# A change to a kernel

A Trainium2 kernel in raw Bass. Each change is traced through the code before it is run; then its result is given, and at the end why.

## The inputs

From the reference program:

~~~python
D_MODEL = 2048
BATCH = 1
SEQ = 256
DEPTH = 1
A_HEADS = 16
A_KV_HEADS = 4
A_HEAD_DIM = 64
A_GROUP = A_HEADS // A_KV_HEADS
WINDOW = 128
A_BLOCK = 128
A_Q_WIDTH = A_HEADS * A_HEAD_DIM
A_KV_WIDTH = A_KV_HEADS * A_HEAD_DIM
N_BUCKETS = 32
MAX_DISTANCE = 128
B_HEADS = 4
B_KEY_DIM = 128
B_VAL_DIM = 256
B_QK_WIDTH = B_HEADS * B_KEY_DIM
B_V_WIDTH = B_HEADS * B_VAL_DIM
B_GATE_RANK = 16
B_GATE_TAU = 16.0
B_CHUNK = 64
D_FF = -(-(8 * D_MODEL) // (3 * 256)) * 256
EPS = 1e-6
NEG_INF = -1e30
IN_SPLITS = (A_Q_WIDTH, A_KV_WIDTH, A_KV_WIDTH,
             B_QK_WIDTH, B_QK_WIDTH, B_V_WIDTH, B_GATE_RANK, B_V_WIDTH,
             D_MODEL, D_MODEL)
IN_WIDTH = sum(IN_SPLITS)
CHUNK = 64
Q_BLOCK = 128
ROPE_THETA = 500000.0
N_MEM = 256
MLA_HEADS = 8
MLA_NOPE = 128
MLA_ROPE = 64
MLA_V = 128
MLA_Q_LORA = 512
MLA_KV_LORA = 256
DSA_HEADS = 8
DSA_HEAD_DIM = 128
DSA_ROT = DSA_HEAD_DIM // 4
IDX_HEADS = 16
IDX_DIM = 64
IDX_ROT = IDX_DIM // 4
TOPK_MAX = 256
X_HEADS = 4
def setup_inputs(seed=0):
    out = dict(first_inputs(seed))
    for name, value in second_inputs(seed + 1).items():
        if name != "x":
            out[name + "_2"] = value
    return out
def setup_inputs(seed=0):
    import zlib
    import numpy as np
    out = dict(_drawn_inputs(seed))
    spreads = {}
    factors = {'sinks': 4.952,
     'gla_norm_g': 3.458,
     'g_cq_2': 8.0,
     'g_ckv_2': 8.0,
     'g_cross_2': 8.0,
     'g_mem_2': 8.0,
     'g_mlp_2': 9.563,
     'g_final_2': 7.934}
    for name, (base, spread) in spreads.items():
        noise = np.random.default_rng([zlib.crc32(name.encode()), seed]).standard_normal(out[name].shape)
        drawn = base * np.exp(spread * noise) if base else spread * noise
        out[name] = __import__('jax').numpy.asarray(drawn.astype(out[name].dtype))
    for name, factor in factors.items():
        out[name] = (out[name] * factor).astype(out[name].dtype)
    return out
~~~

## The kernel

This version passes the check below. Parts that the changes do not touch are left out, as marked.

~~~python
from contextlib import ExitStack
import numpy as np
import concourse.bass as bass
from concourse import mybir
F32 = mybir.dt.float32
F32R = mybir.dt.float32r
I32 = mybir.dt.int32
ALU = mybir.AluOpType
ACT = mybir.ActivationFunctionType
X = mybir.AxisListType.X
P = 128
SEQ, D = 256, 2048
NT = SEQ // P
DC = D // P
EPS = 1e-6
NEG = -1e30
RING = 4
LEAD = RING - 1
CK = 2
COLS = 512
A_HEADS, A_KV, A_DIM = 16, 4, 64
G_HEADS, G_KEY, G_VAL, G_RANK, CHUNK = 4, 128, 256, 16, 64
M_HEADS, M_NOPE, M_ROPE, M_VAL = 8, 128, 64, 128
S_HEADS, S_DIM, S_ROT = 8, 128, 32
I_HEADS, I_DIM, I_ROT = 16, 64, 16
TOPK = 64
TWO_PI = 2 * np.pi
TWO_PI_PARTS = (6.28125, float(np.float16(TWO_PI - 6.28125)), float(TWO_PI - 6.28125 - float(np.float16(TWO_PI - 6.28125))))
PI_BELOW = float(np.nextafter(np.float32(np.pi), np.float32(0)))
ROUND = 1.5 * 2.0 ** 23
C_HEADS, C_DIM = 4, 128
D_FF1, D_FF2 = 5632, 8192
IN1_GLOW = 3 * COLS + 4 * COLS
IN1_OBG = IN1_GLOW + G_RANK
IN1_GA = IN1_OBG + G_HEADS * G_VAL
IN1_GB = IN1_GA + D
IN2_CQ, IN2_CKV, IN2_QD = 0, 512, 832
IN2_QI = IN2_QD + 3 * S_HEADS * S_DIM
IN2_KI = IN2_QI + I_HEADS * I_DIM
C_IDENT, C_TRI, C_REST, C_CAUSAL, C_ZERO, C_CMASK, C_IND, C_FREQ, C_HOT = 0, 128, 256, 384, 512, 640, 768, 770, 802
C_BIASW = 384
C_END = C_HOT + C_BIASW
def constants():
    c = np.zeros((P, C_END), np.float32)
    s, t = np.arange(P)[:, None], np.arange(P)[None, :]
    same = s // CHUNK == t // CHUNK
    c[:, C_IDENT:C_IDENT + P] = s == t
    c[:, C_TRI:C_TRI + P] = (same & (s <= t)) / 16.0
    c[:, C_REST:C_REST + P] = (same & (s > t)) / 16.0
    c[:, C_CAUSAL:C_CAUSAL + P] = same & (s <= t)
    c[:, C_CMASK:C_CMASK + P] = np.where(t // CHUNK <= s // CHUNK, 0.0, NEG)
    c[:, C_IND:C_IND + 2] = (s // CHUNK == np.arange(2)[None]) / 16.0
    half = M_ROPE // 2
    c[:, C_FREQ:C_FREQ + half] = (500000.0 ** (-np.arange(half) / half)).astype(np.float32)
    dist = 255 - np.arange(C_BIASW)
    d = np.maximum(dist, 0)
    large = 16 + (np.log(np.maximum(d, 1).astype(np.float32) / 16) / np.float32(np.log(8.0)) * 16).astype(np.int32)
    bucket = np.where(d < 16, d, np.minimum(large, 31))
    seen = (dist >= 0) & (dist < 128)
    for m in range(C_BIASW):
        if seen[m]:
            c[bucket[m], C_HOT + m] = 1.0
        else:
            c[32, C_HOT + m] = NEG
    return c
TRANSPOSES = {
}
def xp(name, src, col, width, n, dst, idx, mode):
    TRANSPOSES[name] = (src, col, width, n, dst, idx, mode)
for j in range(4):
    xp(f"mem{j}", "mem", 512 * j, 128, 4, "memT", 4 * j, "gain")
    xp(f"u{j}", "u", 512 * j, 128, 4, "xT", 4 * j, "split")
    xp(f"aq{j}", "qkva", 256 * j, 64, 4, "aqT", 4 * j, "act" if j % 2 else "dve")
    xp(f"merged{j}", "merged", 512 * j, 128, 4, "xT", 4 * j, "split")
xp("ak", "qkva", 1024, 64, 4, "akT", 0, "act")
for j in range(2):
    xp(f"ya{j}", "qkva", 512 * j, 128, 4, "yT", 4 * j, "split")
    xp(f"yb{j}", "gla", 512 * j, 128, 4, "yT", 8 + 4 * j, "split")
xp("glow", "glow", 0, 16, 1, "glowT", 0, "dve")
# ... lines 80 to 97 left out
for name, src, i0 in (("hid0", "hb0", 0), ("glu6", "hb0", 20), ("glu5", "hb0", 16), ("relu6", "hb1", 20),
                      ("relu4", "hb1", 12)):
    xp(name, src, 0, 128, 4, "hT", i0, "split")
xp("co", "cqo", 0, 128, 4, "coT", 0, "split")
def attention_groups():
    groups = []
    for kind, heads in (("A", A_HEADS), ("M", M_HEADS), ("S", S_HEADS), ("C", C_HEADS)):
        for t in range(NT):
            for h in range(0, heads, 2):
                groups.append((kind, t, h, SEQ if t or kind == "C" else P))
    return groups
GROUPS = attention_groups()
GROUP0 = {k: [g[0] for g in GROUPS].index(k) for k in "AMSC"}
NGROUPS = {k: sum(g[0] == k for g in GROUPS) for k in "AMSC"}
def attention_slots(kind):
    a, n = GROUP0[kind], NGROUPS[kind]
    slots = []
    for j in range(n + 2):
        slot = [("scores", a + j)] if j < n else []
        if 0 <= j - 1 < n:
            slot.append(("probs_T", a + j - 1))
        if 0 <= j - 2 < n:
            slot.append(("output", a + j - 2))
        slots.append(slot)
    return slots
NORM_OF = {"w_k_cross_2": 0, "w_v_cross_2": 0, "w_in": 1, "w_ffn_gate": 2, "w_ffn_up": 2, "w_in_2": 4, "w_q_cross_2": 5,
           "w_up_2": 6}
def make_block(w, k0, kc, c0, n, lhs, l0, evac, arg=0, needs=()):
    return dict(w=w, k0=k0, kc=kc, c0=c0, n=n, lhs=lhs, l0=l0, evac=evac, arg=arg, needs=needs, norm=NORM_OF.get(w))
def tiles_in(b):
    return -(-b["kc"] // CK)
def block_steps(*args, **kw):
    b = make_block(*args, **kw)
    return [("tile", b, k) for k in range(tiles_in(b))] + [("evac", b, (0, 1))]
def both(name):
    return [("T", name, t) for t in range(NT)]
def weave(dense, slots, every):
    out, slots, n = [], list(slots), 0
    for s in dense:
        out.append(s)
        if s[0] == "tile":
            n += 1
            if n % every == 0 and slots:
                out += slots.pop(0)
    for s in slots:
        out += s
    return out
def pieces_of_norm(n, j, ts=(0, 1)):
    return [s for t in ts for s in (("ssq", n, j, t), ("gained", n, j, t))]
def after_tiles(steps, placed):
    return [x for s in steps for x in [s] + (placed.get(s[2], []) if s[0] == "tile" else [])]
def into_norm(n, blocks, turns):
    out = []
    for j, b in enumerate(blocks):
        if b is None:
            continue
        steps = [("tile", b, k) for k in range(tiles_in(b))] + [("evac", b, (0, 1))]
        out += after_tiles(steps, {k: both(f"u{i}") for (jj, k), i in turns.items() if jj == j}) + pieces_of_norm(n, j)
    return out
def out_of_norm(n, first, whole=None):
    tiles = [("tile", first, k) for k in range(whole or tiles_in(first))]
    return after_tiles(tiles, {0: [("rstd", n, 0), ("rstd", n, 1)], 2: both("u3")}) + (
        [] if whole else [("evac", first, (0, 1))])
U_NEEDS = ("u0", "u1", "u2", "u3")
def schedule():
    S = []
    mem_k = make_block("w_k_cross_2", 0, DC, 0, 512, "memT", 0, "ckv", 0, ("mem0", "mem1", "mem2", "mem3"))
    S += [("gain_T",)]
    for t in range(NT):
        T = [("T", f"mem{j}", t) for j in range(4)]
# ... lines 168 to 280 left out
def hidden_needs(name, n):
    return (None,) * (n - 1) + (name,)
UNIT_STEPS = ("T", "probs_T", "bias_row", "gate_z", "gate_sum", "gate_rest", "gate_decay", "state", "gla_att",
# ... lines 284 to 289 left out
        kind = s[0]
        at = dict(c, nth=seen.get(kind, 0))
        seen[kind] = at["nth"] + 1
        if kind in ("tile", "part"):
# ... lines 294 to 324 left out
        elif kind in ("rstd", "c_norm", "gla_norm"):
# ... lines 326 to 330 left out
        elif kind in UNIT_STEPS:
# ... lines 332 to 343 left out
        elif kind in ("swiglu_up", "relu2_up"):
# ... lines 345 to 363 left out
def build(nc, t_in, out):
    SCHEDULE, TILES, LAST_UNIT, SHAPES = schedule()
    ctx = ExitStack()
    with ctx:
        def sem(name):
            return ctx.enter_context(nc.semaphore(name))
        base = (nc.sbuf_base + 63) // 64 * 64
        top = [base]
        def put(name, shape, dt=F32, at=None):
            size = 4 * int(np.prod(shape[1:]))
            off = top[0] if at is None else at
            if at is None:
                top[0] += (size + 63) // 64 * 64
            assert off + size <= nc.sbuf_usable_end, (name, off + size - nc.sbuf_usable_end)
            return nc.alloc_sbuf_tensor_at(name, shape, dt, offset=off)
# ... lines 379 to 388 left out
        ARENA = top[0]
        K = 1024
        def arena(name, shape, at, dt=F32):
            return put(name, shape, dt, at=ARENA + int(at * K))
# ... lines 393 to 400 left out
        SH = 52
# ... lines 402 to 405 left out
        bias = arena("bias", [P, A_HEADS, SEQ], SH)
# ... lines 407 to 428 left out
        brow = arena("brow", [A_HEADS, C_BIASW], SH + 46)
# ... lines 430 to 456 left out
        SM = 92
# ... lines 458 to 461 left out
        pos_i = arena("pos_i", [P, NT], 104.25, I32)
        ang = arena("ang", [P, 4, NT, 32], 100)
        ckv = arena("ckv", [P, 2, NT, 512], 0)
        ckT = arena("ckT", [P, C_HEADS, SEQ], 8)
        cqo = arena("cqo", [P, NT, 512], 12)
        cqT = arena("cqT", [P, C_HEADS, SEQ], 16)
        coT = (arena("coT_hi", [P, 4, SEQ], 20, F32R), arena("coT_lo", [P, 4, SEQ], 24, F32R))
        acc = [[ctx.enter_context(nc.psum_tensor(f"acc{p}{t}", [P, 512], F32)) for t in range(NT)] for p in range(2)]
        bank = [ctx.enter_context(nc.psum_tensor(f"unit{i}", [P, 512], F32)) for i in range(2)]
        psS = ctx.enter_context(nc.psum_tensor("psS", [P, 2, 256], F32))
        psO = ctx.enter_context(nc.psum_tensor("psO", [P, 2, 256], F32))
        keep_kv = nc.dram_tensor("keep_kv", [2, SEQ, 512], F32, kind="Internal")
        keep_bias = nc.dram_tensor("keep_bias", [A_HEADS, P, C_BIASW], F32, kind="Internal")
        w_landed = [sem(f"w_landed{i}") for i in range(RING)]
        hi_split = sem("hi_split")
        lo_split = sem("lo_split")
        tile_done = sem("tile_done")
        acc0_done = sem("acc0_done")
        acc_free = [[sem(f"acc{p}{t}_free") for t in range(NT)] for p in range(2)]
        unit_done = sem("unit_done")
        unit_hi = sem("unit_hi")
        unit_free = [sem(f"unit{i}_free") for i in range(2)]
        sc_done = sem("scores_done")
        sc_read = sem("scores_read")
        max_done = sem("max_done")
        exp_done = sem("exp_done")
        out_acc = sem("attention_out_acc")
        out_done = sem("attention_out_done")
        ident_in, const_in = sem("ident_in"), sem("const_in")
        mem0_in = [sem(f"mem0_in{j}") for j in range(4)]
        mem1_in = sem("mem1_in")
        gain_mem_in = sem("gain_mem_in")
        x_in = [sem("x_in"), sem("x_again_in")]
        gain_in = [None] + [sem(f"gain_in{i}") for i in range(1, 8)]
        small_in, gcq_in = sem("small_in"), sem("gcq_in")
        ckv_kept, ckv_back = sem("ckv_kept"), sem("ckv_back")
        bias_kept, bias_in = sem("bias_kept"), sem("bias_in")
        out_stored = sem("out_stored")
        gain_turned, gain_T_ready = sem("gain_turned"), sem("gain_T_ready")
        squares = sem("squares")
        gained = sem("gained")
        x_gained = sem("x_gained")
        mean_ready, rstd_ready = sem("mean_ready"), sem("rstd_ready")
        half_known = sem("half_known")
        x_normed = sem("x_normed")
        result_ready = [sem("result01_ready"), sem("result23_ready")]
        z_exp, z_log = sem("z_exp"), sem("z_log")
        la_ready = sem("la_ready")
        decay_exp = sem("decay_exp")
# ... lines 511 to 521 left out
        def acc_ready(eng, b, t, last_tile):
            if t == 0:
                eng.wait_ge(acc0_done, b + 1)
            else:
                eng.wait_ge(tile_done, last_tile + 1)
        def block_read(eng, b, t):
            eng.wait_ge(acc_free[b % 2][t], b // 2 + 1)
        def units_read(eng, n):
            for i in range(2):
                if n >= i:
                    eng.wait_ge(unit_free[i], (n - i) // 2 + 1)
        def over_rms(norm, t):
            if norm is None:
                return 1.0
            c = 13 + 2 * t if norm == 4 else 4 * norm + t
            return stat[:, c:c + 1]
        def norm_known(eng, norm, root):
            if norm is not None:
                eng.wait_ge(rstd_ready, root + 1)
        BLOCK = {}
        for s, at in SCHEDULE:
            if s[0] == "evac":
                BLOCK[s[1]["evac"], s[1]["arg"]] = at["block"]
        BUF = dict(qkva=qkva, gla=gla, glow=glow, idx=idx, c=c_sb, mq=mq, mkv=mkv, dsa=dsa, cqo=cqo)
        SRC = dict(mem=mem_sb, qkva=qkva, gla=gla, glow=glow, merged=sigA, idx=idx, c=c_sb, mout=mout, dsa=dsa, cqo=cqo)
        LHS = dict(memT=memT, xT=xT, yT=yT, cT=cT, coT=coT, hT=hT)
        DST = dict(aqT=aqT, akT=akT, glowT=glowT, gqT=gqT, gkT=gkT, iqT=iqT, ikT=ikT, krT=krT, mqT=mqT, mrT=mrT,
# ... lines 549 to 563 left out
        def heads_view(which, t):
            if which == "idx":
                return idx[:, t, 0:1088].rearrange("p (h d) -> p h d", d=I_DIM), I_ROT // 2
            if which == "kr":
                return c_sb[:, t, 768:832].rearrange("p (h d) -> p h d", d=M_ROPE), M_ROPE // 2
            if which == "mq":
                return mq[:, t, :].rearrange("p (h d) -> p h d", d=M_NOPE + M_ROPE)[:, :, M_NOPE:], M_ROPE // 2
            return dsa[:, t, 0:2048].rearrange("p (h d) -> p h d", d=S_DIM), S_ROT // 2
        def attention(kind):
            if kind == "A":
                return s1, p1, pT1, A_DIM ** -0.5, A_DIM
            scale = {"M": (M_NOPE + M_ROPE) ** -0.5, "S": S_DIM ** -0.5, "C": C_DIM ** -0.5}[kind]
            return s2, p2, pT2, scale, 128
        def values(kind, kt, h):
            if kind == "A":
                return qkva[:, kt, 1280 + (h // 4) * 64:1280 + (h // 4 + 1) * 64]
            if kind == "M":
                return mkv[:, kt, h * 256 + 128:(h + 1) * 256]
            if kind == "S":
                return dsa[:, kt, 2048 + h * 128:2048 + (h + 1) * 128]
            return ckv[:, 1, kt, h * 128:(h + 1) * 128]
        def outputs(kind, t, h, dv):
            to = {"A": qkva, "M": mout, "S": dsa, "C": cqo}[kind]
            return to[:, t, h * dv:(h + 2) * dv].rearrange("p (i v) -> p i v", i=2)
        ident = cst[:, C_IDENT:C_IDENT + P]
        block = ctx.enter_context(nc.Block())
        @block.sync
        def _(sp):
            tok = lambda a: a.rearrange("(t p) d -> p t d", p=P)
            sp.dma_start(cst[:, C_IDENT:C_IDENT + P], t_in["const"][:, C_IDENT:C_IDENT + P]).then_inc(ident_in, 16)
            for j in range(4):
                c = slice(512 * j, 512 * j + 512)
                sp.dma_start(mem_sb[:, 0, c], t_in["mem_2"][0, 0:P, c]).then_inc(mem0_in[j], 16)
            def tile(slot, free, src, kc, n):
                if free is not None:
                    sp.wait_ge(lo_split, free)
                sp.dma_start(w_raw[:, slot, 0:kc, 0:n], src.rearrange("(c p) n -> p c n", p=P)).then_inc(
                    w_landed[slot], 16)
            for s, at in SCHEDULE:
                i = at["tile"]
                if s[0] == "tile" or s[0] == "part" and s[3] == 0:
                    b, k = s[1], s[2]
                    kc = min(CK, b["kc"] - k * CK)
# ... lines 607 to 614 left out
                elif s[0] == "swiglu_up":
                    with sp.Fori(1, s[2]) as r:
                        for j, w in enumerate(("w_ffn_gate", "w_ffn_up")):
                            for k in range(8):
                                tile(k % RING, i - 16 + 8 * j + k - RING + 1 + r * 16,
                                     t_in[w][2 * k * P:(2 * k + 2) * P, bass.ds(r * 512 + s[1] * 512, 512)], 2, 512)
                elif s[0] == "relu2_up":
                    with sp.Fori(1, s[2] // 2) as r:
# ... lines 623 to 643 left out
        def _(pool):
            steps = [0]
            def after(ins):
                steps[0] += 1
                ins.then_inc(pool_step, 1)
                pool.wait_ge(pool_step, steps[0])
            def rows(dst, vec, sm):
                pool.dma_start(dst, vec.unsqueeze(0).broadcast_to([P, vec.shape[0]])).then_inc(sm, 16)
            after(pool.memset(relb[32:33, :], 1.0))
            pool.dma_start(relb[0:32, :], t_in["rel_bias"]).then_inc(small_in, 16)
# ... lines 654 to 657 left out
            for t in range(NT):
                pool.dma_start(pos_i[:, t:t + 1], t_in["positions_2"][0, t * P:(t + 1) * P].unsqueeze(1)).then_inc(small_in, 16)
            roots = [0]
            after(pool.memset(stat[:, 100:108], -0.5))
            def rstd(c0, n):
                roots[0] += 1
                pool.wait_ge(mean_ready, roots[0])
                v = stat[:, c0:c0 + n]
                pool.tensor_tensor(v, v, stat[:, 100:100 + n], ALU.pow).then_inc(rstd_ready, 1)
# ... lines 667 to 679 left out
            for s, at in SCHEDULE:
# ... lines 681 to 683 left out
                elif s[0] == "gain":
# ... lines 685 to 689 left out
                    if n == 5:
                        pool.wait_ge(c_normed, 4)
                        pool.wait_ge(out_done, GROUP0["S"] + NGROUPS["S"])
                        pool.dma_start(ckv[:], keep_kv.ap().rearrange("a (t p) d -> p a t d", p=P)).then_inc(ckv_back, 16)
                    name = ["", "", "norm_ffn_g", "norm_final_g", "g_mix_2", "g_cross_2", "g_mlp_2", "g_final_2"][n]
                    vec = t_in[name]
                    rows((gain4 if n == 4 else gain)[:], vec if len(vec.shape) == 1 else vec[0], gain_in[n])
                elif s[0] == "gained":
# ... lines 698 to 709 left out
                    elif n > 1:
                        block_read(pool, at["block"], t)
                    dst, g = (u_x, gain_x) if n == 1 else (u, gain4 if n == 3 else gain)
                    src = u if n == 3 else x_sb
                    pool.tensor_tensor(dst[:, t, c], src[:, t, c], g[:, c], ALU.mult).then_inc(gained, 1)
                elif s[0] == "rstd":
                    n, t = s[1], s[2]
                    if n == 3:
                        rstd(12 + 2 * t, 2)
                    else:
                        rstd(4 * n + t, 1)
                elif s[0] == "c_norm":
                    rstd(66, 4)
                elif s[0] == "keep_ckv":
                    for i in range(2):
                        for t in range(NT):
                            block_read(pool, BLOCK["ckv", i], t)
                    pool.dma_start(keep_kv.ap().rearrange("a (t p) d -> p a t d", p=P), ckv1[:]).then_inc(ckv_kept, 16)
                elif s[0] == "bias_row":
                    units_read(pool, at["unit"])
                    pool.dma_start(keep_bias[:, :, :], brow[:].unsqueeze(1).broadcast_to([A_HEADS, P, C_BIASW])).then_inc(
                        bias_kept, 16)
                    pool.wait_ge(bias_kept, 16)
                    pool.dma_start(bias[:], bass.AP(tensor=keep_bias, offset=P - 1,
                                                    ap=[[C_BIASW - 1, P], [P * C_BIASW, A_HEADS], [1, SEQ]])).then_inc(bias_in, 16)
                elif s[0] == "gate_log":
                    for t in range(NT):
                        pool.wait_ge(z_log, t + 1)
                        pool.tensor_tensor(la[:, t, :], enb[:, t, :], eb[:, t, :], ALU.subtract).then_inc(la_ready, 1)
                elif s[0] == "gate_sum":
                    t = s[1]
                    pool.wait_ge(decay_exp, t + 1)
                    pool.tensor_tensor(gla[:, t, 0:512], gla[:, t, 0:512], eb[:, t, :], ALU.mult).then_inc(gq_ready, 1)
                elif s[0] == "gate_rest":
                    t = s[1]
                    units_read(pool, at["unit"])
                    after(pool.tensor_tensor(kst[:, t, :], kst[:, t, :], gla[:, t, 512:1024], ALU.mult))
                    pool.tensor_tensor(gla[:, t, 512:1024], gla[:, t, 512:1024], enb[:, t, :], ALU.mult).then_inc(
                        gk_ready, 1)
                elif s[0] == "evac" and s[1]["evac"] in ("sigA", "sigB"):
                    buf, col = (sigA if s[1]["evac"] == "sigA" else sigB), s[1]["arg"]
                    for t in range(NT):
# ... lines 752 to 754 left out
                elif s[0] == "gla_norm":
                    rstd(50, 8)
                    for t in range(NT):
                        pool.wait_ge(ob_normed, t + 1)
                        v = gla[:, t, 0:1024]
                        pool.tensor_tensor(v, v, obg[:, t, :], ALU.mult).then_inc(ob_ready, 1)
                elif s[0] == "evac" and s[1]["evac"] == "merge":
                    j = s[1]["arg"] // 512
                    for t in range(NT):
# ... lines 764 to 787 left out
        def _(act):
            act.dma_start(gain_rows[:], t_in["g_mem_2"][0].rearrange("(c p) -> c p", p=P)).then_inc(gain_mem_in, 16)
            def split_hi(i, slot, uses, free, kc=CK, n=COLS):
                act.wait_ge(w_landed[slot], uses)
                if free is not None:
                    act.wait_ge(tile_done, free)
                act.activation(w_hi[:, slot, 0:kc, 0:n], w_raw[:, slot, 0:kc, 0:n], ACT.Copy).then_inc(hi_split, 1)
            def lead(i, more=0):
                if isinstance(more, int) and i + more >= TILES:
                    return
                static = isinstance(more, int) and more == 0
                split_hi(i, i % RING, 16 * (i // RING + 1) + (0 if static else more * (16 // RING)),
                         (i - RING + 1 if i >= RING else None) if static else i - RING + 1 + more,
                         *(SHAPES.get(i, (CK, COLS)) if static else (CK, COLS)))
            def hi(bk, w, n, dst, i0, t):
                act.activation(dst[0][0:w, i0:i0 + n, t * P:(t + 1) * P],
                               bank[bk][0:w, 0:n * P].rearrange("p (c q) -> p c q", q=P), ACT.Copy).then_inc(unit_hi, 1)
            def hidden_hi(c, t, unit):
                act.wait_ge(unit_done, unit)
                act.activation(hT[0][:, bass.ds(c, 4), t * P:(t + 1) * P],
                               bank[t][:].rearrange("p (c q) -> p c q", q=P), ACT.Copy).then_inc(unit_hi, 1)
            for s, at in SCHEDULE:
                U, B = at["unit"], at["block"]
                if s[0] == "lead" or s[0] == "tile":
                    lead(at["lead"])
                elif s[0] == "scaled" and s[2] < 2:
                    _, n, j, t = s
                    c = slice(512 * j, 512 * j + 512)
                    act.wait_ge(rstd_ready, at["root"] + 1)
                    act.wait_ge(gained, at["gained"] + 1)
                    act.activation(u[:, t, c], u[:, t, c], ACT.Copy, scale=stat[:, 4 * n + t:4 * n + t + 1]).then_inc(
                        result_ready[0], 1)
                elif s[0] == "gain_T":
                    act.wait_ge(gain_turned, 1)
                    act.activation(gain_T[:], psO[:, 0, 0:DC], ACT.Copy).then_inc(gain_T_ready, 1)
                elif s[0] == "ssq":
                    _, n, j, t = s
# ... lines 825 to 833 left out
                        act.wait_ge(squares, at["squares"])
                    act.activation(unwanted[:], src[:, t, c], ACT.Square, accum_out=sums[:, n, t, j:j + 1]).then_inc(squares, 1)
                    if n == 3:
                        act.wait_ge(x_gained, 2 * j + t + 1)
                        act.wait_ge(squares, at["squares"] + 1)
                        act.activation(unwanted[:], u[:, t, c], ACT.Square, accum_out=sums[:, 8, t, j:j + 1]).then_inc(
                            squares, 1)
                elif s[0] == "T":
                    name, t = s[1], s[2]
                    _, _, w, n, dst, i0, mode = TRANSPOSES[name]
                    if mode == "split":
                        act.wait_ge(unit_done, U + 1)
                        hi(U % 2, w, n, LHS[dst], i0, t)
                    elif mode == "gain":
                        act.wait_ge(gain_T_ready, 1)
                        act.wait_ge(unit_done, U + 1)
                        for c in range(i0, i0 + n):
                            ins = act.activation(memT[0][:, c, t * P:(t + 1) * P], bank[U % 2][:, (c - i0) * P:(c - i0 + 1) * P],
                                                 ACT.Copy, scale=gain_T[:, c:c + 1])
                        ins.then_inc(unit_hi, 1)
                    elif mode == "act":
                        if name == "ak" and t == 0:
                            act.wait_ge(ckv_kept, 16)
                        act.wait_ge(unit_done, U + 1)
                        scale = G_KEY ** -0.5 if name == "gq" else 1.0
                        act.activation(DST[dst][0:w, i0:i0 + n, t * P:(t + 1) * P],
                                       bank[U % 2][0:w, 0:n * P].rearrange("p (c q) -> p c q", q=P),
                                       ACT.Copy, scale=scale).then_inc(unit_free[U % 2], 1)
                elif s[0] == "evac":
                    b, what, arg, n = B, s[1]["evac"], s[1]["arg"], s[1]["n"]
                    last = at["tile"] - 1
                    ac = acc[b % 2]
                    if what == "ckv":
                        acc_ready(act, b, 0, last)
                        norm_known(act, 0, 1)
                        act.activation(ckv1[:, arg, 0, :], ac[0][:], ACT.Copy, scale=over_rms(0, 0)).then_inc(
                            acc_free[b % 2][0], 1)
                    elif what in BUF and 0 in s[2]:
                        if what == "gla" and arg == 0:
                            act.wait_ge(gained, 8)
                        acc_ready(act, b, 0, last)
                        norm_known(act, s[1]["norm"], at["root"])
                        act.activation(BUF[what][:, 0, arg:arg + n], ac[0][:, 0:n], ACT.Copy,
                                       scale=over_rms(s[1]["norm"], 0)).then_inc(acc_free[b % 2][0], 1)
                    elif what == "obg":
                        skip = G_RANK if arg == 0 else 0
                        for t in range(NT):
                            acc_ready(act, b, t, last)
                            if skip:
                                act.activation(glow[:, t, :], ac[t][:, 0:skip], ACT.Copy, scale=over_rms(1, t))
                            act.wait_ge(half_known, 1)
                            act.activation(obg[:, t, arg:arg + n - skip], ac[t][:, skip:n], ACT.Tanh,
# ... lines 886 to 912 left out
                elif s[0] == "probs_T":
# ... lines 914 to 917 left out
                    act.activation(attention(kind)[2][:, g % 2, 0:n, :],
                                   bank[U % 2][:, 0:n * P].rearrange("p (c q) -> p c q", q=P), ACT.Copy).then_inc(
                        unit_free[U % 2], 1)
                elif s[0] == "gate_z":
# ... lines 922 to 924 left out
                elif s[0] == "gate_log":
                    for t in range(NT):
                        act.wait_ge(z_exp, t + 1)
                        act.activation(eb[:, t, :], eb[:, t, :], ACT.Ln, bias=1.0).then_inc(z_log, 1)
                elif s[0] == "gate_sum":
                    t = s[1]
                    act.wait_ge(unit_done, U + 1)
                    act.activation(eb[:, t, :], bank[U % 2][:], ACT.Exp).then_inc(decay_exp, 1)
                    act.activation(enb[:, t, :], bank[U % 2][:], ACT.Exp, scale=-1.0).then_inc(unit_free[U % 2], 1)
                elif s[0] == "gate_rest":
                    t = s[1]
# ... lines 936 to 938 left out
                elif s[0] == "gate_decay":
                    act.wait_ge(unit_done, U + 1)
                    act.activation(decay[:], bank[U % 2][:, 0:16], ACT.Exp).then_inc(unit_free[U % 2], 1)
                elif s[0] == "gla_out" and s[2] == 0:
                    act.wait_ge(unit_done, U + 1)
                    act.activation(gla[:, s[1], 0:512], bank[U % 2][:], ACT.Copy).then_inc(unit_free[U % 2], 1)
                elif s[0] == "gla_norm":
                    units_read(act, U - 1)
# ... lines 947 to 970 left out
                elif s[0] in ("swiglu_up", "relu2_up"):
# ... lines 972 to 974 left out
                    with act.Fori(1, s[2] if glu else s[2] // 2) as r:
# ... lines 976 to 978 left out
                        for t in range(NT):
                            if t == 0:
                                act.wait_ge(acc0_done, B + 1 + r * 2)
                            else:
                                act.wait_ge(tile_done, T0 + 8 + m)
                            if glu:
                                act.wait_ge(acc_free[1][t], B // 2 + r)
# ... lines 986 to 992 left out
                        if not glu:
                            for t in range(NT):
                                if t == 0:
                                    act.wait_ge(acc0_done, B + 2 + r * 2)
                                else:
                                    act.wait_ge(tile_done, T0 + 16 + m)
                                act.activation(hb[:, 1, t, :], acc[1][t][:], ACT.Relu,
                                               scale=over_rms(6, t)).then_inc(acc_free[1][t], 1)
# ... lines 1001 to 1008 left out
        def _(pe):
            def products(ac, b_lhs, l0, kc, slot, n, t, start, stop):
                hi_, lo_ = b_lhs
                for c in range(kc):
                    for m, (a, w) in enumerate(((hi_, w_hi), (lo_, w_hi), (hi_, w_lo))):
                        ins = pe.matmul(ac[t][:, 0:n], a[:, l0 + c, t * P:(t + 1) * P], w[:, slot, c, 0:n],
                                        start=start and c == 0 and m == 0, stop=stop and c == kc - 1 and m == 2)
                return ins
            def dense_tile(i, p, free, lhs, l0, kc, n, first, last, more=0, ts=(0, 1)):
                pe.wait_ge(lo_split, i + 1 + more)
                for t in ts:
                    if first and free is not None:
                        pe.wait_ge(acc_free[p][t], free)
                    ins = products(acc[p], lhs, l0, kc, i % RING, n, t, first, last)
                    if t == 0 and last:
                        ins.then_inc(acc0_done, 1)
                if 1 in ts:
                    ins.then_inc(tile_done, 1)
            def bank_free(n):
                if n >= 2:
                    pe.wait_ge(unit_free[n % 2], n // 2)
            def transpose_pieces(bk, pieces, w):
                for i, a in enumerate(pieces):
                    ins = pe.transpose(bank[bk][0:w, i * P:(i + 1) * P], a, ident)
                ins.then_inc(unit_done, 1)
# ... lines 1034 to 1082 left out
            def score_terms(kind, h, t):
                q = slice(t * P, (t + 1) * P)
                if kind == "A":
                    return [(aqT[:, h, q], akT[:, h // 4])]
                if kind == "M":
                    return [(mqT[:, h, q], mkT[:, h]), (mrT[:, h, q], krT[:, 0])]
                if kind == "S":
                    return [(sqT[:, h, q], skT[:, h])]
                return [(cqT[:, h, q], ckT[:, h])]
            LAST_T = {"A": "ak", "M": "mr1", "S": "sk1", "C": "cqq"}
            for s, at in SCHEDULE:
                U, B = at["unit"], at["block"]
# ... lines 1095 to 1219 left out
                    def pieces(j, t):
                        return [hb[:, j, t, c * P:(c + 1) * P] for c in range(4)]
# ... lines 1222 to 1237 left out
                elif s[0] == "down":
                    n, T0 = s[3] // CK, at["tile"]
                    with pe.Fori(0, 2) as r:
                        for j in range(2):
                            for k in range(n):
                                if j == 0 and k in (0, n - 2):
                                    for t in range(NT):
                                        pe.wait_ge(unit_free[t], U // 2 - (k == 0))
# ... lines 1246 to 1248 left out
        def _(dve):
            steps = [0]
            def after(ins):
                steps[0] += 1
                ins.then_inc(dve_step, 1)
                dve.wait_ge(dve_step, steps[0])
            def lead(i, more=0):
                if isinstance(more, int) and i + more >= TILES:
                    return
                dve.wait_ge(hi_split, i + 1 + more)
                slot = i % RING
                kc, n = SHAPES.get(i, (CK, COLS)) if isinstance(more, int) and more == 0 else (CK, COLS)
                dve.tensor_tensor(w_lo[:, slot, 0:kc, 0:n], w_raw[:, slot, 0:kc, 0:n],
                                  w_hi[:, slot, 0:kc, 0:n].bitcast(F32), ALU.subtract).then_inc(
                    lo_split, 1)
            def lo(bk, w, n, dst, i0, t):
                dve.tensor_tensor(dst[1][0:w, i0:i0 + n, t * P:(t + 1) * P],
                                  bank[bk][0:w, 0:n * P].rearrange("p (c q) -> p c q", q=P),
                                  dst[0][0:w, i0:i0 + n, t * P:(t + 1) * P].bitcast(F32), ALU.subtract).then_inc(
                    unit_free[bk], 1)
            def hidden_lo(bk, c, t):
                dve.tensor_tensor(hT[1][:, bass.ds(c, 4), t * P:(t + 1) * P],
                                  bank[bk][:].rearrange("p (c q) -> p c q", q=P),
                                  hT[0][:, bass.ds(c, 4), t * P:(t + 1) * P].bitcast(F32), ALU.subtract).then_inc(
                    unit_free[bk], 1)
            ones = stat[:, 60:64]
            after(dve.memset(ones, 1.0))
            def rstd(root, c0, n, *widths, by=1.0):
                for i, width in enumerate(widths):
                    v = stat[:, c0 + i * n:c0 + (i + 1) * n]
                    ins = dve.tensor_scalar(v, v, by / width, by * EPS, ALU.mult, ALU.add)
                ins.then_inc(mean_ready, 1)
                dve.wait_ge(rstd_ready, root + 1)
            for s, at in SCHEDULE:
                U, B = at["unit"], at["block"]
# ... lines 1284 to 1325 left out
                        dve.wait_ge(gained, at["gained"] + 1)
                        ins = dve.tensor_scalar(u[:, t, c], u[:, t, c], r, None, ALU.mult)
                    else:
                        dve.wait_ge(gain_in[n], 16)
                        ins = dve.scalar_tensor_tensor(out=u[:, t, c], in0=x_sb[:, t, c], scalar=r, in1=gain[:, c],
                                                       op0=ALU.mult, op1=ALU.mult)
                    ins.then_inc(result_ready[1], 1)
                elif s[0] == "T":
                    name, t = s[1], s[2]
                    _, _, w, n, dst, i0, mode = TRANSPOSES[name]
                    if mode == "split":
                        dve.wait_ge(unit_hi, at["split"] + 1)
                        lo(U % 2, w, n, LHS[dst], i0, t)
                    elif mode == "gain":
                        dve.wait_ge(unit_hi, at["split"] + 1)
                        for c in range(i0, i0 + n):
                            q = slice(t * P, (t + 1) * P)
                            ins = dve.scalar_tensor_tensor(out=memT[1][:, c, q], in0=bank[U % 2][:, (c - i0) * P:(c - i0 + 1) * P],
                                                           scalar=gain_T[:, c:c + 1], in1=memT[0][:, c, q].bitcast(F32),
                                                           op0=ALU.mult, op1=ALU.subtract)
                        ins.then_inc(unit_free[U % 2], 1)
                    elif mode == "dve":
                        if name == "glow" and t == 0:
                            after(dve.memset(glowT[0:32], 1.0))
                        dve.wait_ge(unit_done, U + 1)
                        dve.tensor_copy(DST[dst][0:w, i0:i0 + n, t * P:(t + 1) * P],
                                        bank[U % 2][0:w, 0:n * P].rearrange("p (c q) -> p c q", q=P)).then_inc(
                            unit_free[U % 2], 1)
                elif s[0] == "evac":
                    b, what, arg, n = B, s[1]["evac"], s[1]["arg"], s[1]["n"]
                    last = at["tile"] - 1
                    ac = acc[b % 2]
                    if what == "ckv":
                        acc_ready(dve, b, 1, last)
                        norm_known(dve, 0, 1)
                        dve.tensor_scalar(ckv1[:, arg, 1, :], ac[1][:], over_rms(0, 1), None, ALU.mult).then_inc(
                            acc_free[b % 2][1], 1)
                    elif what in BUF and 1 in s[2]:
                        acc_ready(dve, b, 1, last)
                        norm_known(dve, s[1]["norm"], at["root"])
# ... lines 1366 to 1394 left out
                    elif what == "add":
                        if arg == 0 and s[1]["w"] == "w_out":
                            dve.wait_ge(x_in[1], 16)
                        if arg == 0 and s[1]["w"] == "w_out_2" and s[1]["k0"] == 0:
                            dve.wait_ge(x_normed, 8)
                        for t in s[2]:
                            acc_ready(dve, b, t, last)
                            v = x_sb[:, t, arg:arg + 512]
                            dve.tensor_tensor(v, v, ac[t][:], ALU.add).then_inc(acc_free[b % 2][t], 1)
                elif s[0] == "scores":
                    g = s[1]
                    kind, t, h, nk = GROUPS[g]
                    sb_, _, _, scale, _ = attention(kind)
                    if g == GROUP0["A"]:
                        dve.wait_ge(bias_in, 16)
                        dve.wait_ge(ckv_kept, 16)
                    if g >= 2:
                        dve.wait_ge(exp_done, g - 1)
                    dve.wait_ge(sc_done, g + 1)
                    dst, src = sb_[:, g % 2, :, 0:nk], psS[:, :, 0:nk]
                    if kind == "C":
                        ins = dve.tensor_scalar(dst, src, scale, None, ALU.mult)
                    else:
                        if kind == "A":
                            mask = bias[:, h:h + 2, SEQ - nk:SEQ]
                        elif kind == "M":
                            mask = cst[:, C_CMASK + P - nk:C_CMASK + P].unsqueeze(1).broadcast_to([P, 2, nk])
                        else:
                            mask = sel[:, t, 0:nk].unsqueeze(1).broadcast_to([P, 2, nk])
                        ins = dve.scalar_tensor_tensor(out=dst, in0=src, scalar=scale, in1=mask, op0=ALU.mult, op1=ALU.add)
                    ins.then_inc(sc_read, 1)
                    w = nk
                    if kind == "A":
                        after(dve.tensor_copy(sb_[:, g % 2, :, nk:nk + 1], sinks_b[:, h:h + 2].unsqueeze(2)))
                        w = nk + 1
                    dve.wait_ge(sc_read, g + 1)
                    dve.tensor_reduce(stat[:, 40 + 2 * (g % 2):42 + 2 * (g % 2)], sb_[:, g % 2, :, 0:w], X, ALU.max,
                                      negate=True).then_inc(max_done, 1)
                elif s[0] == "output":
# ... lines 1434 to 1441 left out
                    dve.tensor_tensor(outputs(kind, t, h, dv), psO[:, :, 0:dv],
                                      stat[:, 118:120].unsqueeze(2).broadcast_to([P, 2, dv]), ALU.mult).then_inc(out_done, 1)
                elif s[0] == "bias_row":
                    dve.wait_ge(const_in, 16)
                    dve.wait_ge(unit_done, U + 1)
                    dve.tensor_copy(brow[:], bank[U % 2][0:A_HEADS, 0:C_BIASW]).then_inc(unit_free[U % 2], 1)
                elif s[0] == "gate_z":
                    t = s[1]
# ... lines 1450 to 1474 left out
                elif s[0] == "gla_out" and s[2] == 2:
                    dve.wait_ge(unit_done, U + 1)
                    dve.tensor_copy(gla[:, s[1], 512:1024], bank[U % 2][:]).then_inc(unit_free[U % 2], 1)
                elif s[0] == "gla_norm":
                    dve.wait_ge(head_squares, 8)
# ... lines 1480 to 1544 left out
                elif s[0] in ("swiglu_up", "relu2_up"):
                    glu, n = s[0] == "swiglu_up", s[2]
                    T0, B, S0 = at["tile"] - 16, B - 2, at["split"] - (0 if glu else 2)
                    with dve.Fori(1, n if glu else n // 2) as r:
# ... lines 1549 to 1554 left out
                        for t in range(NT):
                            dve.wait_ge(unit_hi, S0 - 2 + t + 1 + r * (2 if glu else 4))
                            hidden_lo(t, (r - 1) * 4 if glu else (r - 1) * 8 + 4, t)
                        for k in range(8):
                            lead(T0 + 8 + k + LEAD, r * 16)
                        for t in range(NT):
                            if glu:
                                if t == 0:
                                    dve.wait_ge(acc0_done, B + 2 + r * 2)
                                else:
                                    dve.wait_ge(tile_done, T0 + 16 + r * 16)
                                dve.wait_ge(acc_free[0][t], B // 2 + 1 + r)
                                dve.scalar_tensor_tensor(out=hb[:, 0, t, :], in0=acc[1][t][:], scalar=over_rms(2, t),
# ... lines 1568 to 1572 left out
                        if not glu:
                            for t in range(NT):
                                dve.wait_ge(unit_hi, S0 + t + 1 + r * 4)
                                hidden_lo(t, r * 8, t)
                elif s[0] == "down":
                    n, T0 = s[3] // CK, at["tile"]
                    with dve.Fori(0, 2) as r:
                        for j in range(2):
                            for k in range(n):
                                lead(T0 + n * j + k + LEAD, r * (2 * n))
                            for t in range(NT):
                                if t == 0:
                                    dve.wait_ge(acc0_done, B + j + 1 + r * 2)
                                else:
                                    dve.wait_ge(tile_done, T0 + n * (j + 1) + r * (2 * n))
                                v = x_sb[:, t, bass.ds(r * 1024 + 512 * j, 512)]
                                dve.tensor_tensor(v, v, acc[j][t][:], ALU.add).then_inc(acc_free[j][t], 1)
def kernel(**inputs):
# ... lines 1591 to 1596 left out
    for name, a in [*inputs.items(), ("const", constants())]:
        a = _np.ascontiguousarray(a)
        arrays[f"in_{name}"] = a
        t_in[name] = nc.dram_tensor(f"in_{name}", a.shape, _mybir.dt.from_np(a.dtype), kind="ExternalInput").ap()
        if name.startswith("w_"):
            t_in[name] = t_in[name][0]
    out = nc.dram_tensor("out_0", (1, SEQ, D), _mybir.dt.float32, kind="ExternalOutput").ap()
# ... lines 1604 to 1607 left out
~~~

## The check

Each version is built for the chip and then run in the instruction-level simulator with its race detector on. The run must end, and the outputs must be finite and agree with the reference within bounds. A version can fail by a data race, a semaphore race, a deadlock, NaN or inf, wrong values, a read of memory that it has not written, or a refusal by the build. The simulator fills memory that was never written with NaN and refuses most reads of bytes that still belong to an earlier tile. The race detector takes semaphore waits and drains, with what follows from them, as order. Queue order serves between TensorE's matmuls and transposes, except in the row-tile case below; on another engine it does not order a compute instruction's write after an earlier compute instruction's read, whatever the distance. It also counts as data races, when nothing orders them, two engines on one PSUM bank and 32-partition quadrant, reads included; two matmuls from different row tiles of one tiling mode into one bank and quadrant; and two Pool instructions in which different Q7 cores both read or both write the same 16 partitions, the cores being counted from each operand's start partition. A wait on an engine's compute instruction covers its earlier compute instructions. Most reads of SBUF or PSUM bytes last written under another tensor's name are refused, padding included.

## Change 1, to the kernel above

~~~diff
--- before.py
+++ after.py
@@ -39,6 +39,8 @@
 IN2_KI = IN2_QI + I_HEADS * I_DIM
 C_IDENT, C_TRI, C_REST, C_CAUSAL, C_ZERO, C_CMASK, C_IND, C_FREQ, C_HOT = 0, 128, 256, 384, 512, 640, 768, 770, 802
 C_BIASW = 384
+BIAS_PIECES = 4
+BIAS_HEADS = 16 // BIAS_PIECES
 C_END = C_HOT + C_BIASW
 def constants():
     c = np.zeros((P, C_END), np.float32)
@@ -471,7 +473,7 @@
         psS = ctx.enter_context(nc.psum_tensor("psS", [P, 2, 256], F32))
         psO = ctx.enter_context(nc.psum_tensor("psO", [P, 2, 256], F32))
         keep_kv = nc.dram_tensor("keep_kv", [2, SEQ, 512], F32, kind="Internal")
-        keep_bias = nc.dram_tensor("keep_bias", [A_HEADS, P, C_BIASW], F32, kind="Internal")
+        keep_bias = nc.dram_tensor("keep_bias", [A_HEADS, C_BIASW], F32, kind="Internal")
         w_landed = [sem(f"w_landed{i}") for i in range(RING)]
         hi_split = sem("hi_split")
         lo_split = sem("lo_split")
@@ -495,7 +497,7 @@
         gain_in = [None] + [sem(f"gain_in{i}") for i in range(1, 8)]
         small_in, gcq_in = sem("small_in"), sem("gcq_in")
         ckv_kept, ckv_back = sem("ckv_kept"), sem("ckv_back")
-        bias_kept, bias_in = sem("bias_kept"), sem("bias_in")
+        bias_kept, bias_in = sem("bias_kept"), [sem(f"bias_in{i}") for i in range(BIAS_PIECES)]
         out_stored = sem("out_stored")
         gain_turned, gain_T_ready = sem("gain_turned"), sem("gain_T_ready")
         squares = sem("squares")
@@ -585,6 +587,9 @@
         def outputs(kind, t, h, dv):
             to = {"A": qkva, "M": mout, "S": dsa, "C": cqo}[kind]
             return to[:, t, h * dv:(h + 2) * dv].rearrange("p (i v) -> p i v", i=2)
+        def turned(name, bk, w, n):
+            v = bank[bk][0:w, 0:n * P].rearrange("p (c q) -> p c q", q=P)
+            return v[:, :, ::-1] if name[:2] in ("aq", "ya") else v
         ident = cst[:, C_IDENT:C_IDENT + P]
         block = ctx.enter_context(nc.Block())
         @block.sync
@@ -727,11 +732,14 @@
                     pool.dma_start(keep_kv.ap().rearrange("a (t p) d -> p a t d", p=P), ckv1[:]).then_inc(ckv_kept, 16)
                 elif s[0] == "bias_row":
                     units_read(pool, at["unit"])
-                    pool.dma_start(keep_bias[:, :, :], brow[:].unsqueeze(1).broadcast_to([A_HEADS, P, C_BIASW])).then_inc(
-                        bias_kept, 16)
+                    pool.dma_start(keep_bias[:, :], brow[:]).then_inc(bias_kept, 16)
                     pool.wait_ge(bias_kept, 16)
-                    pool.dma_start(bias[:], bass.AP(tensor=keep_bias, offset=P - 1,
-                                                    ap=[[C_BIASW - 1, P], [P * C_BIASW, A_HEADS], [1, SEQ]])).then_inc(bias_in, 16)
+                    for i in range(BIAS_PIECES):
+                        h = i * BIAS_HEADS
+                        pool.wait_ge(tile_done, at["tile"] + 2 + 4 * i)
+                        pool.dma_start(bias[:, h:h + BIAS_HEADS, :],
+                                       bass.AP(tensor=keep_bias, offset=h * C_BIASW,
+                                               ap=[[1, P], [C_BIASW, BIAS_HEADS], [1, SEQ]])).then_inc(bias_in[i], 16)
                 elif s[0] == "gate_log":
                     for t in range(NT):
                         pool.wait_ge(z_log, t + 1)
@@ -799,9 +807,8 @@
                 split_hi(i, i % RING, 16 * (i // RING + 1) + (0 if static else more * (16 // RING)),
                          (i - RING + 1 if i >= RING else None) if static else i - RING + 1 + more,
                          *(SHAPES.get(i, (CK, COLS)) if static else (CK, COLS)))
-            def hi(bk, w, n, dst, i0, t):
-                act.activation(dst[0][0:w, i0:i0 + n, t * P:(t + 1) * P],
-                               bank[bk][0:w, 0:n * P].rearrange("p (c q) -> p c q", q=P), ACT.Copy).then_inc(unit_hi, 1)
+            def hi(name, bk, w, n, dst, i0, t):
+                act.activation(dst[0][0:w, i0:i0 + n, t * P:(t + 1) * P], turned(name, bk, w, n), ACT.Copy).then_inc(unit_hi, 1)
             def hidden_hi(c, t, unit):
                 act.wait_ge(unit_done, unit)
                 act.activation(hT[0][:, bass.ds(c, 4), t * P:(t + 1) * P],
@@ -843,7 +850,7 @@
                     _, _, w, n, dst, i0, mode = TRANSPOSES[name]
                     if mode == "split":
                         act.wait_ge(unit_done, U + 1)
-                        hi(U % 2, w, n, LHS[dst], i0, t)
+                        hi(name, U % 2, w, n, LHS[dst], i0, t)
                     elif mode == "gain":
                         act.wait_ge(gain_T_ready, 1)
                         act.wait_ge(unit_done, U + 1)
@@ -856,8 +863,7 @@
                             act.wait_ge(ckv_kept, 16)
                         act.wait_ge(unit_done, U + 1)
                         scale = G_KEY ** -0.5 if name == "gq" else 1.0
-                        act.activation(DST[dst][0:w, i0:i0 + n, t * P:(t + 1) * P],
-                                       bank[U % 2][0:w, 0:n * P].rearrange("p (c q) -> p c q", q=P),
+                        act.activation(DST[dst][0:w, i0:i0 + n, t * P:(t + 1) * P], turned(name, U % 2, w, n),
                                        ACT.Copy, scale=scale).then_inc(unit_free[U % 2], 1)
                 elif s[0] == "evac":
                     b, what, arg, n = B, s[1]["evac"], s[1]["arg"], s[1]["n"]
@@ -1261,9 +1267,8 @@
                 dve.tensor_tensor(w_lo[:, slot, 0:kc, 0:n], w_raw[:, slot, 0:kc, 0:n],
                                   w_hi[:, slot, 0:kc, 0:n].bitcast(F32), ALU.subtract).then_inc(
                     lo_split, 1)
-            def lo(bk, w, n, dst, i0, t):
-                dve.tensor_tensor(dst[1][0:w, i0:i0 + n, t * P:(t + 1) * P],
-                                  bank[bk][0:w, 0:n * P].rearrange("p (c q) -> p c q", q=P),
+            def lo(name, bk, w, n, dst, i0, t):
+                dve.tensor_tensor(dst[1][0:w, i0:i0 + n, t * P:(t + 1) * P], turned(name, bk, w, n),
                                   dst[0][0:w, i0:i0 + n, t * P:(t + 1) * P].bitcast(F32), ALU.subtract).then_inc(
                     unit_free[bk], 1)
             def hidden_lo(bk, c, t):
@@ -1335,7 +1340,7 @@
                     _, _, w, n, dst, i0, mode = TRANSPOSES[name]
                     if mode == "split":
                         dve.wait_ge(unit_hi, at["split"] + 1)
-                        lo(U % 2, w, n, LHS[dst], i0, t)
+                        lo(name, U % 2, w, n, LHS[dst], i0, t)
                     elif mode == "gain":
                         dve.wait_ge(unit_hi, at["split"] + 1)
                         for c in range(i0, i0 + n):
@@ -1348,8 +1353,7 @@
                         if name == "glow" and t == 0:
                             after(dve.memset(glowT[0:32], 1.0))
                         dve.wait_ge(unit_done, U + 1)
-                        dve.tensor_copy(DST[dst][0:w, i0:i0 + n, t * P:(t + 1) * P],
-                                        bank[U % 2][0:w, 0:n * P].rearrange("p (c q) -> p c q", q=P)).then_inc(
+                        dve.tensor_copy(DST[dst][0:w, i0:i0 + n, t * P:(t + 1) * P], turned(name, U % 2, w, n)).then_inc(
                             unit_free[U % 2], 1)
                 elif s[0] == "evac":
                     b, what, arg, n = B, s[1]["evac"], s[1]["arg"], s[1]["n"]
@@ -1405,8 +1409,9 @@
                     g = s[1]
                     kind, t, h, nk = GROUPS[g]
                     sb_, _, _, scale, _ = attention(kind)
+                    if kind == "A" and t == 0 and h % BIAS_HEADS == 0:
+                        dve.wait_ge(bias_in[h // BIAS_HEADS], 16)
                     if g == GROUP0["A"]:
-                        dve.wait_ge(bias_in, 16)
                         dve.wait_ge(ckv_kept, 16)
                     if g >= 2:
                         dve.wait_ge(exp_done, g - 1)
~~~

### Trace

1. Hunks in order.
- Constants `BIAS_PIECES = 4`, `BIAS_HEADS = 4`.
- `keep_bias` in DRAM shrinks from `[16, 128, 384]` to `[16, 384]`.
- `bias_in` becomes a list of four semaphores.
- New helper `turned(name, bk, w, n)` reads a transposed unit bank, reversed in its last axis for names beginning "aq" or "ya".
- Pool `bias_row`: one copy of `brow` out, then four loads of `bias`, each behind a `tile_done` wait.
- ACT `hi` and mode "act", DVE `lo` and mode "dve": they take `turned`, and `hi` and `lo` gain an argument.
- DVE `scores`: waits on `bias_in[h // BIAS_HEADS]` at t = 0.

2. What the old bias held. The old offset was `P - 1` with partition step 383 and head step 128*384. Partition p, head h, column s therefore read row p of that head's copies at column 127 - p + s. With `dist = 255 - m` the distance is 128 + p - s, so row p was query p.

3. What the new bias holds. `offset=h * C_BIASW`, `ap=[[1, P], [C_BIASW, BIAS_HEADS], [1, SEQ]]` reads brow[h, p + s]. The distance is 255 - p - s = 128 + (127 - p) - s, which makes row p query 127 - p. For t = 0 the mask is `bias[:, h:h + 2, 128:256]`, s = 128 + k, distance (127 - p) - k. Both query tiles are reversed within 128 rows, consistently.

4. Bounds. The last piece has h = 12: offset 4608, largest index 4608 + 127 + 3*384 + 255 = 6142, and the tensor has 6144 elements. Piece 0 ends at 1534, piece 1 (h = 4) at 3070. Destination `[128, 4, 256]` matches the source shape. All reads fall on elements that the copy out of all 16 rows wrote.

5. Does the query order reverse everywhere it must? `aq0..aq3` write aqT through `turned`: odd ones by ACT, even ones by DVE, both changed. aqT column p is then query 127 - p. Keys come from "ak", whose first two letters do not match, and values from `qkva[:, kt, 1280...]` are untouched. `score_terms` uses a whole 128-column slice, so score row p is query 127 - p, matching step 3.

6. Do other operations along the row depend on the query? The sink is one value per head from `sinks_b[:, h:h + 2]`; the maximum is per row. The output lands in `outputs("A")`, that is qkva rows in reversed order. "ya0" and "ya1" read qkva columns 0 to 1023 and write yT; they are split mode, so `hi` and `lo` both read the bank reversed. In `lo`, `dst[0]` is already in restored order and the bank is read reversed, so the difference pairs equal tokens. "yb" comes from gla and stays forward. The order is restored before the dense product.

7. Operand legality. The reversed view is a PSUM read with dim 0 still the partitions and a last step of -1. The skill's account of SBUF says partitions come from dim 0 alone and later dims are element steps; the DVE material allows unit steps of either sign. The fp32 element starts stay aligned. One PSUM input is used in `lo`, the other is SBUF. The view stays within n*P ≤ 512 columns of one bank, so the bank footprint and hence the bank ordering by `unit_done` and `unit_free` is unchanged.

8. Copy out and in. `pool.dma_start(keep_bias[:, :], brow[:]).then_inc(bias_kept, 16)`, then `pool.wait_ge(bias_kept, 16)`. The DMA page of the Trainium skill says the full increment of 16 means all data landed, so the four loads read finished data. brow is written by DVE, and `units_read(pool, at["unit"])` stands ahead of the copy as before; with that wait on the bank's free count including the DVE copy, the read is ordered.

9. Is each bias piece read only after it landed? A groups at t = 0 have h = 0, 2, ..., 14. The new condition fires at h = 0, 4, 8, 12, waiting on pieces 0, 1, 2, 3. h = 2 reads heads 2 and 3, piece 0; h = 6 reads 6 and 7, piece 1; h = 14 reads piece 3. Groups with t = 1 follow all four waits on the same engine. Each semaphore has one DMA, so no two in-flight DMAs share a count.

10. Do the later writes hit an earlier tenant of bias? The loads come after the same waits as the old one and only later; the readers wait on each piece. Whoever takes the region after the scores follows reads that follow all four loads. No earlier use of the region loses a wait, since none was removed; the single `bias_in` wait became four.

11. Can the `tile_done` waits deadlock with DVE? With T = `at["tile"]`, targets are T + 2, T + 6, T + 10, T + 14. A tile step issues the lead three ahead, so DVE having passed tile step i has issued lead i + 3. Piece i needs tiles through T + 1 + 4i, hence leads after tile step T + 4i - 2. Piece 0 needs leads that are issued before bias_row. If slots woven by `weave` began right at T, slot j follows (j + 1)*every tiles: piece 1 in slot 2 needs 3 tiles, piece 2 in slot 4 needs 7, piece 3 in slot 6 needs 11. With every = 2 there are 6, 10 and 14. With bias_row earlier than the attention the margin only grows. No DVE cycle appears for such a spacing.

12. Can Pool's own stall close a cycle? Pool now does nothing after bias_row until tile T + 13 is done. Its later duties include `rstd` (evacuations wait on `rstd_ready`), `gained` and `gate_log`. If one of these followed bias_row and were needed by a tile before T + 14, the run would hang. The position of bias_row lies in the left-out part of `schedule`, so this cannot be settled. The gates themselves need the glow block, four gla blocks (32 tiles of 2048 rows) after the qkva blocks in column order, which suggests distance but does not fix it.

13. Does `tile_done` reach the targets? It rises by one per dense tile, with waits such as `tile_done, T0 + 16 + m` far beyond in later layers, and only PE increments it. T + 14 is reached.

14. Weighing. The arithmetic of the reversed order closes on both ends, the bounds close by 2 elements, and each bias read has its own wait. The riskiest new access is the piecewise read of bias, closed by `dve.wait_ge(bias_in[h // BIAS_HEADS], 16)`. The remaining doubt is the Pool stall of step 12, a hang if the unseen placement is bad. The forecast is a pass.

Verdict before the run: it passes the check (chance of passing: 80 in 100).

### Result

The version passed the check. It also gave the right result on a Trainium2 chip.

## Why change 1 passed

A near version failed with a semaphore race:

~~~text
SemaphoreRace: DVE (I-17697) waits for semaphore $144 bias_in >= 16, which can be met by Pool (I-2386) (incremented it to 16) and also by Pool (I-2392) (incremented it to 64): on hardware the wait may pass after either.
~~~

From that version to this one:

~~~diff
--- before.py
+++ after.py
@@ -498,5 +498,5 @@
         small_in, gcq_in = sem("small_in"), sem("gcq_in")
         ckv_kept, ckv_back = sem("ckv_kept"), sem("ckv_back")
-        bias_kept, bias_in = sem("bias_kept"), sem("bias_in")
+        bias_kept, bias_in = sem("bias_kept"), [sem(f"bias_in{i}") for i in range(BIAS_PIECES)]
         out_stored = sem("out_stored")
         gain_turned, gain_T_ready = sem("gain_turned"), sem("gain_T_ready")
@@ -740,5 +740,5 @@
                         pool.dma_start(bias[:, h:h + BIAS_HEADS, :],
                                        bass.AP(tensor=keep_bias, offset=h * C_BIASW,
-                                               ap=[[1, P], [C_BIASW, BIAS_HEADS], [1, SEQ]])).then_inc(bias_in, 16)
+                                               ap=[[1, P], [C_BIASW, BIAS_HEADS], [1, SEQ]])).then_inc(bias_in[i], 16)
                 elif s[0] == "gate_log":
                     for t in range(NT):
@@ -1411,5 +1411,5 @@
                     sb_, _, _, scale, _ = attention(kind)
                     if kind == "A" and t == 0 and h % BIAS_HEADS == 0:
-                        dve.wait_ge(bias_in, 16 * (h // BIAS_HEADS + 1))
+                        dve.wait_ge(bias_in[h // BIAS_HEADS], 16)
                     if g == GROUP0["A"]:
                         dve.wait_ge(ckv_kept, 16)
~~~

`bias` is now filled by four Pool DMAs that no wait on their own completion separates: the Pool wait before each one is on `tile_done`. The easiest place to break it was therefore how DVE learns that piece i has landed.

Here each DMA increments its own semaphore, `.then_inc(bias_in[i], 16)`, and DVE waits `bias_in[h // BIAS_HEADS], 16` at h = 0, 4, 8, 12 of t = 0. Sixteen can then come only from that piece.

In the near version all four shared `bias_in`, with waits at 16, 32, 48 and 64. The message names the wait for 16: I-2386 raises the count to 16, I-2392 raises it to 64, and the wait "may pass after either". The two ends match four increments of 16.

The message supplies the checker's rule. The DMA page of the Trainium skill gives the mechanism: a DMA's increment of 16 comes in parts from engines that finish independently, so two DMAs in flight on one semaphore can fill each other's count, and each in-flight slot needs its own. The near version on a chip: not run.

The values hold as well: row p of `bias` is query 127 - p, `turned` reverses "aq" to match, and reversing "ya" restores the order.

The trace in hindsight. The forecast was right. Step 9 decided it: "Each semaphore has one DMA, so no two in-flight DMAs share a count", the very point on which the near version failed.

Step 14 is false in "the bounds close by 2 elements": the largest index read is 6142 and the last valid one is 6143, so one element is spare. Step 12 is false in "32 tiles of 2048 rows": four blocks of 2048 rows make 32 tiles, each of 256 rows.

Step 11 assumed where the slots begin and "every = 2", and step 12 left the placement of `bias_row` open; both rest on left-out schedule lines. The pass and the chip run settle that no such hang occurs in this version.

To carry over. When one DMA is cut into several whose completions are waited for separately, check that each in-flight piece has its own semaphore, unless each later increment is ordered after the earlier wait or after the increments which that wait counts; without such an order, rising thresholds on one shared semaphore do not tell which piece has landed.
